# A change to a kernel

A Trainium2 kernel in raw Bass. Each change is traced through the code before it is run; then its result is given, and at the end why.

## The inputs

From the reference program:

~~~python
D_MODEL = 1024
BATCH = 1
SEQ = 256
DEPTH = 2
DEC_BATCH = 8
DEC_SEQ = 4
PAST_LEN = 256
PAGE_SIZE = 128
HEAD_DIM = 64
H_A = 8
H_B = 8
MIX_W_EVEN = (H_A + H_B) * HEAD_DIM
DIL_PATTERNS = ((128, 1), (512, 4), (2048, 16))
WINDOW_MAX = 2048
DIL_Q_BLOCK = 64
SB_Q_BLOCK = 128
SB_BIAS_INIT = -6.0
H_C = 4
DK_C = 128
DV_C = 128
H_D = 16
P_D = 64
N_D = 64
G_D = 4
D_INNER_D = H_D * P_D
CONV_W = 4
CONV_DIM = D_INNER_D + 2 * G_D * N_D
MIX_W_ODD = H_C * DV_C + D_INNER_D
IN_W_ODD = 2 * H_C * DK_C + 2 * H_C * DV_C + D_INNER_D + CONV_DIM + H_D
CHUNK = 64
D_FF = 2816
N_EXPERTS = 8
TOP_K = 2
D_FF_E = 3584
N_EVEN = (DEPTH + 1) // 2
N_ODD = DEPTH // 2
EPS = 1e-6
kernel_name = 'hybrid_dilated_stickbreak_hgrn2_mamba2_step'
~~~

The reference program's inputs, by name, type and shape:

~~~text
x_prompt: float32 [1, 256, 1024]
x_sample: float32 [8, 4, 1024]
cache_win_k: float32 [8, 1, 256, 8, 64]
cache_win_v: float32 [8, 1, 256, 8, 64]
cache_sb_k: float32 [20, 1, 128, 8, 64]
cache_sb_v: float32 [20, 1, 128, 8, 64]
page_table: int32 [8, 2]
state_hgrn: float32 [8, 1, 4, 128, 128]
state_ssm: float32 [8, 1, 16, 64, 64]
state_conv: float32 [8, 1, 3, 1536]
norm_mix_even: float32 [1, 1024]
w_in_even: float32 [1, 1024, 3072]
w_out_even: float32 [1, 1024, 1024]
sb_bias: float32 [1, 8]
norm_ffn_even: float32 [1, 1024]
w1_ffn: float32 [1, 1024, 2816]
w3_ffn: float32 [1, 1024, 2816]
w2_ffn: float32 [1, 2816, 1024]
norm_mix_odd: float32 [1, 1024]
w_in_odd: float32 [1, 1024, 4624]
hgrn_lb_logits: float32 [2, 512]
hgrn_gain: float32 [1, 512]
conv_w: float32 [1, 4, 1536]
conv_b: float32 [1, 1536]
dt_bias: float32 [1, 16]
a_log: float32 [1, 16]
d_skip: float32 [1, 16]
ssm_gain: float32 [1, 1024]
w_out_odd: float32 [1, 1536, 1024]
norm_ffn_odd: float32 [1, 1024]
w_router: float32 [1, 1024, 8]
we1: float32 [1, 8, 1024, 3584]
we3: float32 [1, 8, 1024, 3584]
we2: float32 [1, 8, 3584, 1024]
norm_final: float32 [1024]
~~~

## The kernel

This version passes the check below. Parts that the changes do not touch are left out, as marked.

~~~python
from contextlib import ExitStack
import concourse.bass as bass
import numpy as np
from concourse import mybir
F32 = mybir.dt.float32
F32R = mybir.dt.float32r
I32 = mybir.dt.int32
ALU = mybir.AluOpType
ACT = mybir.ActivationFunctionType
AX = mybir.AxisListType.X
P = 128
D = 1024
DC = D // P
TP = 256
NB, NT = 8, 4
TS = NB * NT
T = TP + TS
TILES = ((0, P), (P, P), (TP, TS))
# ... lines 19 to 27 left out
NE = 8
FE = 3584
FEC = FE // P
EPS = 1e-6
# ... lines 32 to 35 left out
CAP = 96
# ... lines 37 to 48 left out
VEC = {"norm_mix_even": 0, "norm_ffn_even": 8, "norm_mix_odd": 16, "norm_ffn_odd": 24, "norm_final": 32,
# ... lines 50 to 127 left out
    at, out = 0, {}
# ... lines 129 to 135 left out
    def up(self, by=1):
        self.total += by
        return self.sem, by
    def at(self, n):
        assert self.base + n > 0
        return self.sem, self.base + n
    def all(self):
        return self.sem, self.total
class Kernel:
# ... lines 145 to 150 left out
        self.ps = ctx.enter_context(nc.psum_tensor("ps", [P, 8, 512], F32))
# ... lines 152 to 158 left out
    def sb(self, ctx, name, shape, dt=F32):
        return ctx.enter_context(self.nc.sbuf_tensor(name, shape, dt))
# ... lines 161 to 171 left out
    def count(self, name):
        if name not in self.counts:
            self.counts[name] = Count(self.ctx.enter_context(self.nc.semaphore(name)))
        return self.counts[name]
# ... lines 176 to 179 left out
    def warm(self, pe, bank, times):
        for _ in range(times):
            pe.matmul(self.ps[:, bank, 0:T], self.const("ident"), self.ones_wide[:, :], start=True, stop=True)
    def const(self, name):
        a, b = self.core_at[name]
        return self.core[:, a:b]
# ... lines 186 to 200 left out
    def slot(self, n, how, width):
# ... lines 202 to 204 left out
        if how == "rows":
            return flat[:, 0:width * D].rearrange("p (k n) -> p k n", k=width)
        return flat.rearrange("p (k w n) -> p k w n", k=DC, w=2)
    def stream(self, sp, upto):
        for n in range(self.issued, min(upto, len(self.blocks))):
# ... lines 210 to 214 left out
            if how == "pair":
                for w, name in enumerate(("w1_ffn", "w3_ffn")):
                    part = self.ins[name][0].rearrange("(k p) n -> p k n", p=P)[:, :, 256 * src:256 * src + 256]
                    sp.dma_start(dst[:, :, w, :], part).then_inc(*loaded.up(16))
            else:
                sp.dma_start(dst, src).then_inc(*loaded.up(16))
            self.landed[n] = loaded.sem, loaded.total
            self.issued = n + 1
    def arrived(self, n):
        return self.landed[n]
def stage_load(k, bias, bias8, pages):
    nc, ins = k.nc, k.ins
    START = k.core_at["ones"][1]
    assert k.core_at["ident"] == (0, P) and START == 2 * P
    with ExitStack() as s:
        tok = k.sb(s, "tok", [P, 3, D])
# ... lines 231 to 237 stand in the diff
                sp.dma_start(k.core[:, 0:START], ins["core_tables"][:, 0:START]).then_inc(*const_in.up(16))
                sp.dma_start(tok[:, 0:2, :], ins["x_prompt"][0].rearrange("(t p) d -> p t d", p=P)).then_inc(*x_in.up(16))
                sp.dma_start(tok[0:TS, 2, :], ins["x_sample"].rearrange("b t d -> (b t) d")).then_inc(*x_in.up(16))
                k.stream(sp, 1)
                sp.dma_start(k.core[:, START:], ins["core_tables"][:, START:]).then_inc(*k.count("tables_in").up(16))
                sp.dma_start(k.attn[:, :], ins["attn_tables"]).then_inc(*k.count("tables_in").up(16))
                sp.dma_start(pages[:, :], ins["page_table"].rearrange("b j -> (b j)").unsqueeze(0)).then_inc(*k.count("pages_in").up(16))
                sp.dma_start(bias8[:, :], ins["sb_bias"].rearrange("a h -> h a")).then_inc(*k.count("bias_in").up(16))
                sp.dma_start(bias[:, :], ins["sb_bias"].broadcast_to([P, 8])).then_inc(*k.count("bias_in").up(16))
            @block.scalar
# ... lines 248 to 256 stand in the diff
                for _ in range(WARM):
                    pe.matmul(k.ps[:, 6, 0:T], k.ones_wide[:, 0:P], k.ones_wide[:, :], start=True, stop=True)
                pe.wait_ge(*const_in.at(16))
# ... lines 260 to 267 stand in the diff
                        mm = pe.transpose(k.ps[:, 1 + c % 4, a:a + n], tok[0:n, i, P * c:P * c + P], ident[0:n, 0:n])
# ... lines 269 to 284 stand in the diff
    def square(self, act, c):
        act.activation(self.k.act[:, c, :], self.k.residual[:, c, :], ACT.Square).then_inc(*self.squared.up())
    def sum(self, pe, c):
        pe.wait_ge(*self.squared.at(c + 1))
        pe.matmul(self.k.ps[:, 0, 0:T], self.k.const("ones"), self.k.act[:, c, :], start=c == 0, stop=c == DC - 1)
    def sums(self, pe):
        for c in range(DC):
            self.sum(pe, c)
# ... lines 293 to 298 stand in the diff
    def roots(self, act, split=None):
# ... lines 300 to 309 stand in the diff
                    split.round_pieces(act, c)
                act.wait_ge(*self.normed.at(c + 1))
                act.copy(self.parts[0][:, c, :], self.k.act[:, c, :]).then_inc(*self.rounded.up())
    def apply(self, dve):
        k, parts = self.k, self.parts
# ... lines 315 to 322 stand in the diff
                                     ALU.mult, ALU.mult).then_inc(*self.normed.up())
            if parts and c >= 1:
                take_rest(c - 1)
        if parts:
            take_rest(DC - 1)
    def await_chunk(self, pe, c):
        pe.wait_ge(*(self.rest if self.parts else self.normed).at(c + 1))
def parts_of(k, s, tag, chunks):
    return [k.sb(s, f"x{n}{tag}", [P, chunks, T], F32R) for n in ("_hi", "_lo")]
class Joined:
    def __init__(self, *bufs):
        self.bufs = list(bufs)
    def __getitem__(self, at):
        p, c, cols = at
        for buf in self.bufs:
# ... lines 338 to 349 left out
        at = slice(2 * n, 2 * n + 2)
# ... lines 351 to 356 left out
class GroupNorm:
    def __init__(self, k, x, rs):
        self.k, self.x, self.rs = k, x, rs
        self.rooted, self.scaled = k.count("root"), k.count("out")
    def roots(self, act):
        act.activation(self.rs, self.rs, ACT.Ln).then_inc(*self.rooted.up())
        act.wait_ge(*self.rooted.at(1))
        act.activation(self.rs, self.rs, ACT.Exp, scale=-0.5).then_inc(*self.rooted.up())
    def scale(self, dve, j):
# ... lines 366 to 368 left out
class Split:
# ... lines 370 to 377 left out
    def start(self):
        for h, (n, _, _, _) in enumerate(self.halves):
# ... lines 380 to 391 left out
    def start_products(self, pe, norm, x, tiles, done):
        self.k.warm(pe, 7, 6)
        pe.wait_ge(*norm.mean.at(1))
# ... lines 395 to 401 left out
        for h in range(2):
            pe.wait_ge(*self.lo_done.at(h + 1))
            for n, (out, _, lo) in enumerate(tiles[h]):
# ... lines 405 to 414 left out
        n, first, raw, _ = self.halves[h]
# ... lines 416 to 426 left out
    def products(self, pe, out, h, cols, rows, x, first, last, source=None):
        hi, lo = self.view(self.hi, h), self.view(self.lo, h)
        for c, r in enumerate(rows):
# ... lines 430 to 434 left out
        for c, r in enumerate(rows):
            mm = pe.matmul(out, lo[:, c, cols], x[0][:, r, :], start=False, stop=last and c == len(rows) - 1)
        return mm
def gemm(k, tag, first, widths, x, copy_out, by_vector=False, upto=None, load_more=None, gain=None):
    done, out = k.count("product_done"), (k.count("even_out"), k.count("odd_out"))
    halves = [(first + n, j == 0, k.slot(first + n, "cols", w)[:, :, 256 * j:256 * j + 256], (DC, 256))
              for n, w in enumerate(widths) for j in range(w // 256)]
    chunks = 2 * len(halves)
    with ExitStack() as s:
        sp_ = Split(k, s, tag, halves, lambda h: done.at(2 * h + 2), pieces=gain is not None)
        norm = Norm(k, s, gain, x) if gain else None
        source = None if norm else x
        x = x if norm else x.parts
        squares = Squares(k)
# ... lines 449 to 503 left out
class RouterHead:
# ... lines 505 to 513 left out
        self.junk = work[:, 512:1024]
        self.gain, self.gains_in = k.const("head_pair"), k.count("x_in")
        at = k.core_at["ssd_past"][0]
# ... lines 517 to 522 left out
    def load(self, sp):
        k = self.k
        sp.dma_start(self.wr, k.ins["w_router"][0].rearrange("(c p) e -> p c e", p=P)).then_inc(*self.wr_in.up(16))
        sp.dma_start(self.gain, k.ins["norm_ffn_odd"][0].unsqueeze(0).broadcast_to([P, D])).then_inc(*self.gains_in.up(16))
        sp.dma_start(self.last_gain, k.ins["norm_final"].unsqueeze(0).broadcast_to([P, D])).then_inc(*self.gains_in.up(16))
# ... lines 528 to 534 left out
    def weigh(self, dve):
        gain = self.k.vec[:, VEC["norm_ffn_odd"]:VEC["norm_ffn_odd"] + DC].unsqueeze(2).broadcast_to([P, DC, NE])
# ... lines 537 to 539 left out
        dve.tensor_tensor(self.wr, self.wr, gain, ALU.mult).then_inc(*self.weighted.up())
# ... lines 541 to 577 left out
    def square(self, act, i, u):
        n = TILES[i][1]
        return act.activation(self.junk[0:n, :], self.turned_at(i, u), ACT.Square, accum_out=self.sums[0:n, u, i:i + 1])
    def take(self, act):
# ... lines 582 to 585 left out
        squared = self.k.count("squared")
        for u in range(2):
            act.wait_ge(*self.turned.at(u + 1))
            for i in range(3 - u):
                if u or i:
                    act.wait_ge(*squared.at(3 * u + i))
                self.square(act, i, u).then_inc(*squared.up())
# ... lines 593 to 611 left out
def gemm_rows(k, tag, first, total, x, source=None, norm=None, head=None):
# ... lines 613 to 616 left out
    last = len(halves) - 1
    with ExitStack() as s:
# ... lines 619 to 623 left out
        squares = Squares(k)
        with k.stage() as block:
# ... lines 626 to 665 left out
            def _(dve):
# ... lines 667 to 675 left out
                for m in range(DC):
                    dve.wait_ge(*half_done.at(last + m + 1))
# ... lines 678 to 700 left out
def stage_attention(k, qkv, v_tokens, k_tokens, keys, bias, bias8, pages):
# ... lines 702 to 705 left out
    with ExitStack() as s:
# ... lines 707 to 724 left out
        scored, taken, z_ready, exped, shifted, weighed, turned, copied, mixed, out = (k.count(n) for n in (
# ... lines 726 to 732 left out
        vals_in, pages_in, bias_in, biased, zeroed = (k.count(n) for n in ("vals_in", "pages_in", "bias_in", "row_bias", "zeroed"))
# ... lines 734 to 737 left out
        with k.stage() as block:
# ... lines 739 to 778 left out
            def _(pe):
                ident = k.const("ident")
# ... lines 781 to 801 left out
                def turn(i):
# ... lines 803 to 806 left out
                    if i >= 1:
                        pe.wait_ge(*copied.at(i))
                    if i >= 3:
                        pe.wait_ge(*copied_late.at(sum(steps[n][1] for n in range(i))))
# ... lines 811 to 817 left out
                def mix(i):
                    m, t, g = steps[i]
                    pe.wait_ge(*copied.at(i + 1))
                    if t:
                        pe.wait_ge(*copied_late.at(sum(steps[n][1] for n in range(i + 1))))
                    if i >= 1:
                        pe.wait_ge(*out.at(i))
                    for kt, j in [(kt, j) for pair in ((0, 2), (1, 3)) for kt in range(t + 1) for j in pair]:
                        h, r = 2 * (4 * m + 2 * g + j % 2) + j // 2, HD * (j // 2)
                        mm = pe.matmul(k.ps[r:r + HD, 4, P * (j % 2):P * (j % 2) + P],
                                       v_tokens[:, kt, HD * h:HD * h + HD], probT[:, kt, j, :], start=kt == 0, stop=kt == t,
                                       skip_group_check=True)
# ... lines 830 to 863 left out
                def mix_s(u):
# ... lines 865 to 868 left out
                    pe.matmul(k.ps[:, 7, :], probTs[0:TS, 2, :], v_tokens[0:TS, 2, at:at + 512], start=True, stop=False,
                              skip_group_check=True)
# ... lines 871 to 1060 left out
            def _(act):
# ... lines 1062 to 1088 left out
                def exps(i):
# ... lines 1090 to 1094 left out
                    if m == 0:
                        if i >= 2:
                            act.wait_ge(*turned.at(i - 1))
                        for j in range(4):
                            ins = act.activation(prob[:, i % 2, j, 0:W], z[:, i % 2, j, 0:W], ACT.Exp, bias=stat[:, i % 2, j:j + 1],
                                                 accum_out=stat[:, i % 2, 4 + j:5 + j])
                        ins.then_inc(*exped.up())
                    else:
# ... lines 1103 to 1107 left out
                        act.activation(ss, ss, ACT.Ln, bias=1.0).then_inc(*exped.up())
                def stick(i):
                    if i < N_STEPS and steps[i][0] == 1:
                        W = P * (steps[i][1] + 1)
                        act.wait_ge(*shifted.at(i - first_new_key + 1))
                        act.activation(prob[:, i % 2, :, 0:W], z[:, i % 2, :, 0:W], ACT.Exp).then_inc(*weighed.up())
                def take_turned(i):
# ... lines 1115 to 1117 left out
                    act.copy(probT[:, 0, :, :], k.ps[:, 2, :].rearrange("p (h n) -> p h n", h=4)).then_inc(*copied.up())
# ... lines 1119 to 1123 left out
                def exps_s(u):
# ... lines 1125 to 1127 left out
                    if u < 2:
                        act.activation(probs[:, :], zs[:, :], ACT.Exp, bias=stats[:, 0:1], accum_out=stats[:, 1:2]).then_inc(*exped_s.up())
                    else:
                        then(act.activation(softs[:, :], zs[:, :], ACT.Abs))
                        then(act.activation(softs[:, :], softs[:, :], ACT.Exp, scale=-1.0))
                        act.activation(softs[:, :], softs[:, :], ACT.Ln, bias=1.0).then_inc(*exped_s.up())
                def stick_s(u):
                    if u >= 2:
                        act.wait_ge(*shifted_s.at(u - 1))
                        act.activation(probs[:, :], zs[:, :], ACT.Exp).then_inc(*weighed_s.up())
# ... lines 1138 to 1175 left out
def stage_ffn_up(k, x, hidden_hi, hidden_lo):
    first = 8
    pair_done, gated, made, rounded, rest = (k.count(n) for n in ("pair_done", "gated", "hidden_made", "rounded", "rest"))
# ... lines 1179 to 1181 left out
    with ExitStack() as s:
# ... lines 1183 to 1186 left out
        with k.stage() as block:
# ... lines 1188 to 1213 left out
            def _(act):
                norm.roots(act, sp_)
                for m in range(FC):
# ... lines 1217 to 1219 left out
                    act.activation(gate[m % 2][:, :], k.ps[:, 2 * (m % 4), 0:T], ACT.Silu).then_inc(*gated.up())
# ... lines 1221 to 1224 left out
            def _(dve):
# ... lines 1226 to 1231 left out
                for m in range(FC):
# ... lines 1233 to 1237 left out
                    dve.wait_ge(*gated.at(m + 1))
# ... lines 1239 to 1245 left out
def stage_in_odd(k, x, proj, conv_in, conv_in_s, dt, xc, hg, dta, par):
# ... lines 1247 to 1268 left out
    with ExitStack() as s:
# ... lines 1270 to 1274 left out
        with k.stage() as block:
# ... lines 1276 to 1328 left out
            def _(act):
# ... lines 1330 to 1332 left out
                def tap(c):
                    act.activation(outs(c), conv_in_s[:, c, :, 0:NT], ACT.Identity, scale=w(0, c), bias=bias(c)).then_inc(*first_tap.up())
                    act.activation(outp(c), conv_in[:, c, 0:TP], ACT.Identity, scale=w(0, c), bias=bias(c)).then_inc(*first_tap.up())
# ... lines 1336 to 1338 left out
                def extra(g):
                    if g == 3:
                        act.wait_ge(*lb_max.at(1))
                        act.activation(lb[:, 4:12], lb[:, 4:12], ACT.Exp).then_inc(*lb_exp.up())
                        act.wait_ge(*par_in.at(48))
                        act.activation(par[:, 3:4], par[:, 1:2], ACT.Exp).then_inc(*a_ready.up())
# ... lines 1345 to 1352 left out
                    if g == 8:
# ... lines 1354 to 1356 left out
                        act.activation(u[:, :], u[:, :], ACT.Ln, bias=1.0).then_inc(*log_ready.up())
                    if g == 9:
                        await_chunks(act, range(F_, F_ + 4))
                        act.activation(keep, f, ACT.Sigmoid, scale=-1.0).then_inc(*sigmoids.up())
                        act.wait_ge(*sigmoids.at(1))
                        act.activation(f, f, ACT.Sigmoid).then_inc(*sigmoids.up())
                    if g == 12:
                        act.wait_ge(*diffed.at(2))
                        act.activation(wend[:, :], wend[:, :], ACT.Exp).then_inc(*ended.up())
                    if g == 13:
                        act.wait_ge(*forget.at(1))
                        act.activation(f, f, ACT.Ln).then_inc(*logged.up())
# ... lines 1369 to 1383 left out
            def _(dve):
# ... lines 1385 to 1400 left out
                def extra(g):
# ... lines 1402 to 1434 left out
                    if g == 15:
# ... lines 1436 to 1440 left out
                        dve.tensor_copy(dta["last"][:, :, 0:3], conv_in[:, :, TP:TP + 3]).then_inc(*dve_step.up())
                        dve.tensor_copy(dta["last"][:, :, 3:27].rearrange("p c (b r) -> p c b r", r=3), conv_in_s[:, :, :, NT:NT + 3])\
# ... lines 1443 to 1460 left out
def stage_hgrn(k, proj, hg, mixed_out, dt, dta, par):
# ... lines 1462 to 1465 left out
    dtt, at_s, last = dta["tok"], dta["tok_s"], dta["last"]
# ... lines 1467 to 1470 left out
    with ExitStack() as s:
# ... lines 1472 to 1503 left out
        with k.stage() as block:
# ... lines 1505 to 1530 left out
            def _(dve):
# ... lines 1532 to 1542 left out
                def scale(l):
# ... lines 1544 to 1573 left out
                for l in range(7):
# ... lines 1575 to 1577 left out
                    if l == 0:
                        dve.wait_ge(*n_["decays"].at(1))
                        dve.wait_ge(*n_["zeroed"].at(1))
# ... lines 1581 to 1593 left out
                for n, dst in enumerate((prompt_of(rs)[:, 0:512], prompt_of(rs)[:, 512:1024], sample_of(rs))):
                    dve.wait_ge(*n_["sum"].at(n + 1))
                    dve.tensor_scalar(dst, k.ps[:, 3 + n, 0:dst.shape[1]], 1.0 / P, EPS, ALU.mult, ALU.add).then_inc(*n_["mean"].up())
                add_state(6)
                add_state(7)
                dve.wait_ge(*n_["gated"].at(4))
                dve.wait_ge(*n_["root"].at(2))
# ... lines 1601 to 1607 left out
            def _(pool):
                pool.memset(q_own[:, :, :], 0.0).then_inc(*n_["zeroed"].up())
            @block.scalar
            def _(act):
                def level_exp(l):
                    x = X2[l % 2]
                    if levels[l] < 64:
                        act.wait_ge(*n_["diff"].at(2 * l + 2))
                        x = x[:, :, 0:span(levels[l])]
                        act.activation(x, x, ACT.Exp).then_inc(*n_["level_exp"].up())
# ... lines 1618 to 1628 left out
                def scale_state(i):
                    hf, c = i // 4, i % 4
                    for b in range(4 * hf, 4 * hf + 4):
                        last = NT * b + NT - 1
# ... lines 1633 to 1640 left out
                act.activation(eg[:, :, :], g[:, :, TP:T], ACT.Exp).then_inc(*n_["decays"].up())
# ... lines 1642 to 1645 left out
                act.activation(kd[:, :, TP:T], kd[:, :, TP:T], ACT.Exp).then_inc(*n_["exp"].up())
# ... lines 1647 to 1652 left out
                for c in range(4):
                    act.mul(gate[:, c, :], gate[:, c, :], k.vec[:, 48 + c:49 + c]).then_inc(*n_["gated"].up())
# ... lines 1655 to 1678 left out
                for n, dst in enumerate((prompt_of(sq)[:, 0:512], prompt_of(sq)[:, 512:1024], sample_of(sq))):
                    act.wait_ge(*n_["y_dot"].at(n + 1))
                    act.activation(dst, k.ps[:, n, 0:dst.shape[1]], ACT.Square).then_inc(*n_["sq"].up())
                act.wait_ge(*n_["mean"].at(3))
                act.activation(rs[:, :, :], rs[:, :, :], ACT.Ln).then_inc(*n_["root"].up())
                act.wait_ge(*n_["root"].at(1))
                act.activation(rs[:, :, :], rs[:, :, :], ACT.Exp, scale=-0.5).then_inc(*n_["root"].up())
# ... lines 1686 to 1695 left out
            def _(pe):
                ident = k.const("ident")
                tile = lambda x, c, i: x[:, c, P * i:P * i + P]
                def samples_dot(bank, at, x1, x2):
                    for c in range(4):
                        mm = pe.matmul(k.ps[TS * c:TS * c + TS, bank, at:at + P], x1[:, c, TP:T], x2[:, :, TP:T], start=True, stop=True,
                                       skip_group_check=True)
# ... lines 1703 to 1787 left out
                pe.matmul(k.ps[:, 2, 0:P], from_state[:, :], ident, start=False, stop=True).then_inc(*n_["y_dot"].up())
                sq = X2[0]
                for n, src in enumerate((prompt_of(sq)[:, 0:512], prompt_of(sq)[:, 512:1024], sample_of(sq))):
                    pe.wait_ge(*n_["sq"].at(n + 1))
                    pe.matmul(k.ps[:, 3 + n, 0:src.shape[1]], k.const("ones"), src, start=True, stop=True).then_inc(*n_["sum"].up())
                state_samples(6)
                state_samples(7)
                pe.wait_ge(*n_["mean"].at(3))
# ... lines 1796 to 1801 left out
                for m, src in enumerate((dta["acum"], dt, dta["wend"])):
                    for i in range(2):
                        pe.transpose(k.ps[:, 7, 48 * i + 16 * m:48 * i + 16 * m + 16], src[:, P * i:P * i + P], ident[0:HM, 0:HM])
                    for w in range(4):
                        pe.matmul(k.ps[TS * w:TS * w + TS, 7, 96 + 16 * m:112 + 16 * m], src[:, TP:T], ident[0:HM, 0:HM], start=True, stop=True,
                                  skip_group_check=True)
# ... lines 1808 to 1815 left out
def stage_ssd(k, proj, xc, dta, mixed_out, source):
# ... lines 1817 to 1819 left out
    with ExitStack() as s:
# ... lines 1821 to 1858 left out
        with k.stage() as block:
# ... lines 1860 to 1872 left out
            def _(pe):
                ident = k.const("ident")
                def y_prompt(j):
# ... lines 1876 to 1881 left out
                    for u in range(2):
                        mm = pe.matmul(k.ps[half(u), bank, P:TP], xt[:, 1, half(2 * j + u)], m[:, u, TP:TP + P], start=False, stop=True,
                                       skip_group_check=True)
# ... lines 1885 to 1916 left out
                for j in range(8):
                    mm = pe.matmul(k.ps[quarter(j % 4), 0, P * (j // 4):P * (j // 4) + P], xc[:, j, TP:T], ident, start=True, stop=True,
                                   skip_group_check=True)
                mm.then_inc(*n_["tokens_turned"].up())
                pe.wait_ge(*x_taken.at(2))
                for j in range(8):
                    mm = pe.matmul(k.ps[quarter(j % 4), 1, P * (j // 4):P * (j // 4) + P], xc[:, 8 + j // 4, TP:T], ident, start=True, stop=True,
                                   skip_group_check=True)
# ... lines 1925 to 1932 left out
                for q in range(4):
                    for J in range(2):
                        r = half(q // 2)
                        mm = pe.matmul(k.ps[quarter(q), 3 + q // 2, TS * J:TS * J + TS], xc[r, 8 + J, TP:T], xc[r, 10 + J, TP:T], start=True, stop=True,
                                       skip_group_check=True)
# ... lines 1938 to 1981 left out
                for g in range(4):
# ... lines 1983 to 1985 left out
                    mm.then_inc(*n_["sum"].up())
            @block.vector
            def _(dve):
# ... lines 1989 to 2005 left out
                def decay_state(j):
                    at = state[:, :, slot(j), :]
                    last = ebc[:, j, NT - 1:TS:NT].unsqueeze(2).broadcast_to([P, NB, 64])
                    dve.tensor_tensor(at, at, last, ALU.mult).then_inc(*dve_step.up())
# ... lines 2010 to 2028 left out
                for n in range(2):
                    r = half(n)
                    dve.tensor_tensor(gms[r, :, :], k.ps[r, 3 + n, 0:2 * TS].rearrange("p (J t) -> p J t", J=2),
                                      k.const("ssd_past_s")[r, :].unsqueeze(1).broadcast_to([64, 2, TS]), ALU.mult).then_inc(*n_["cb_copied"].up())
                score(1)
                dve.wait_ge(*n_["zeroed"].at(1))
# ... lines 2035 to 2086 left out
                for g in range(4):
                    dve.wait_ge(*n_["sum"].at(g + 1))
                    dve.tensor_scalar(rs[:, g, :], k.ps[:, 1 + g, 0:T], 1.0 / 256, EPS, ALU.mult, ALU.add).then_inc(*n_["mean"].up())
            @block.gpsimd
            def _(pool):
                pool.memset(c_own[:, :, :], 0.0).then_inc(*n_["zeroed"].up())
            @block.scalar
            def _(act):
                def decay(j):
# ... lines 2096 to 2107 left out
                    act.activation(d[:, :, :], d[:, :, :], ACT.Exp, scale=-1.0).then_inc(*n_["exp"].up())
# ... lines 2109 to 2111 left out
                def square(j):
                    act.wait_ge(*n_["scaled"].at(j + 1 + (j >= 4)))
                    act.activation(dta["sq"][:, j, 0:TP], mixed_out[:, first_out + j, 0:TP], ACT.Square).then_inc(*n_["sq"].up())
# ... lines 2115 to 2128 left out
                act.activation(ebc[:, :, :], ebc[:, :, :], ACT.Exp).then_inc(*n_["ebc_exp"].up())
                act.wait_ge(*diff_s.at(1))
                act.activation(decs[:, :, :, :], decs[:, :, :, :], ACT.Exp, scale=-1.0).then_inc(*exp_s.up())
# ... lines 2132 to 2151 left out
                act.activation(dta["sq"][:, 0:8, TP:T], mixed_out[:, first_out:first_out + 8, TP:T], ACT.Square).then_inc(*n_["sq"].up())
# ... lines 2153 to 2166 left out
    at = r % DOWN_SLOTS
# ... lines 2168 to 2174 left out
def stage_experts(k, moe, head):
    UP, DOWN = 32, 14
# ... lines 2177 to 2181 left out
    with ExitStack() as s:
# ... lines 2183 to 2186 left out
        tail = k.sb(s, "tail_rows", [TS, D])
        stat = k.sb(s, "row_stat", [P, 3, 2])
        tok = k.sb(s, "xn_tokens", [P, 3, D])
        rows = [head.rows[0], head.rows[1], tail[:, :]]
        first = [tok[0:n, i, :] for i, (_, n) in enumerate(TILES)]
        slots = k.sb(s, "slots", [P, CAP])
        at_first = k.sb(s, "at_first", [P, 3, CAP])
        rstd = k.sb(s, "rstd_tokens", [P, 3])
# ... lines 2195 to 2210 left out
        at_slot = spare[:, D:D + 768].rearrange("p (u i s) -> p u i s", u=2, i=3)
        token_home = spare[:, D + 768:D + 768 + 12 * GROUPS].rearrange("p (u i n) -> p u i n", u=2, i=3)
# ... lines 2213 to 2215 left out
        head.junk = spare[:, 800:800 + 512]
        k.pad_to(s, k.up_at)
        up_ring = moe["up_ring"] = k.sb(s, "up_ring", [P, UP_SLOTS, UP_COLS])
        down_ring = moe["down_ring"] = k.sb(s, "down_ring", [P, DOWN_SLOTS, 2 * D])
        second = [up_ring[0:n, i, 0:D] for i, (_, n) in enumerate(TILES)]
# ... lines 2221 to 2225 left out
        vals_in, rows_in, added, squared, ready, rooted, done, stored = (k.count(x) for x in (
            "vals_in", "rows_in", "residual_added", "squared", "mean", "root", "normed", "stored"))
        summed, copied, averaged, inverted, exp_in, exped, ranked, counted, slotted, found = (k.count(x) for x in (
            "summed", "copied", "scaled", "weighed", "diff", "exped", "ranked", "past_placed", "slotted", "found"))
        half_x, tabled, xn_made, dve_step = (k.count(x) for x in ("placed", "taps", "tokens_copied", "dve_step"))
        cleared, zeros_in, diagonal, spread, own_made, combined = (k.count(x) for x in (
            "zeroed", "kv_stored", "turned_s", "mixed_s", "masked_s", "mixed"))
        def n_before_last(eng):
            return eng.value_load(table[0:1, ITEMS + 1:ITEMS + 2], min_val=NE - 1, max_val=MAX_ITEMS - 1)
        def homes_of(i):
            n = TILES[i][1]
# ... lines 2237 to 2239 left out
        with k.stage() as block:
            xn_in = stored.at(48)
            @block.sync
            def _(sp):
                def free_up(i, b):
                    sp.wait_ge(up_used, i * UP + (b - UP_SLOTS + 2))
                def free_down(i, r):
                    sp.wait_ge(down_used, i * DOWN + (r + 1))
# ... lines 2248 to 2251 left out
                def downs(i, e, blocks):
                    for r in blocks:
                        free_down(i, r)
                        load_down(k, sp, moe, e, r)
# ... lines 2256 to 2261 left out
                late = range(DOWN_SLOTS, DOWN)
# ... lines 2263 to 2271 left out
                e_next = expert(1)
                starts_of_next(0, e_next, range(1))
                downs(0, e, late)
                starts_of_next(0, e_next, range(1, UP_SLOTS))
                last = n_before_last(sp)
                with sp.Fori(1, last) as i:
                    e, e_next = expert(i), expert(i + 1)
                    ups(i, e, range(UP_SLOTS, UP))
                    downs(i, e, range(DOWN_SLOTS))
                    starts_of_next(i, e_next, range(1))
                    downs(i, e, late)
                    starts_of_next(i, e_next, range(1, UP_SLOTS))
                def take_rows(u, dst, landed):
                    for i, (a, n) in enumerate(TILES):
                        sp.dma_start(dst[i], moe["y_dram"].ap()[T * u + a:T * u + a + n, :]).then_inc(*landed.up(16))
                e = slice(NE - 1, NE)
                ups(last, e, range(UP_SLOTS, UP))
                downs(last, e, range(DOWN))
                sp.wait_ge(y_stored, last * 48)
                take_rows(0, first, vals_in)
                sp.wait_ge(up_used, last * UP + (UP + 1))
                take_rows(1, second, rows_in)
                for i, (a, n) in enumerate(TILES):
                    sp.wait_ge(*done.at(i + 1))
                    dst = k.outs[0][0, a:a + n, :] if i < 2 else k.outs[1].rearrange("b t d -> (b t) d")
                    sp.dma_start(dst, rows[i]).then_inc(*stored.up(16))
                sp.wait_ge(*stored.at(96))
            @block.gpsimd
            def _(pool):
                pool.sem_inc(up_used, 1)
                pool.sem_inc(down_used, DOWN_SLOTS)
                pool.sem_inc(silu_done, 1)
                pool.sem_inc(mult_done, 1)
                pool.sem_inc(hid_turned, 1)
                pool.wait_ge(*tabled.at(1))
                last = n_before_last(pool)
                with pool.Fori(0, last) as i:
# ... lines 2309 to 2323 left out
            def _(pe):
                def item(i, opening=False):
                    pe.wait_ge(xg_ready, i + 1)
                    for n in range(2):
                        for w in range(2):
                            pe.wait_ge(mult_done if w else silu_done, i * 2 + (n + 1))
                            for c in range(DC):
# ... lines 2331 to 2333 left out
                                for g in range(3):
                                    for q in range(4):
                                        mm = pe.matmul(k.ps[32 * q:32 * q + 32, 3 * w + g, 0:FW], xg[:, c, g, :], block_of[:, q, :],
                                                       start=c == 0, stop=c == DC - 1, skip_group_check=True)
# ... lines 2338 to 2343 left out
                    for r in range(DOWN):
# ... lines 2345 to 2348 left out
                        for j in range(2):
                            for g in range(3):
                                for q in range(4):
                                    mm = pe.matmul(k.ps[32 * q:32 * q + 32, 6 + g // 2, 256 * (g % 2):256 * (g % 2) + 256],
                                                   hidT[:, 2 * r + j, g, :], block_of[:, j, 256 * q:256 * q + 256],
                                                   start=r == 0 and j == 0 and g != 1, stop=r == DOWN - 1 and j == 1, skip_group_check=True)
# ... lines 2355 to 2362 left out
                def spread_homes():
                    pe.wait_ge(*diagonal.at(2))
                    for i, (_, n) in enumerate(TILES):
                        mm = pe.matmul(homes_of(i), k.const("ones")[0:n, :], at_slot[0:n, :, i, 0:n], start=i != 1, stop=True, skip_group_check=True)
                    mm.then_inc(*spread.up())
                def combine():
                    pe.wait_ge(*own_made.at(6))
                    pe.wait_ge(y_copied, last + 1)
                    pe.wait_ge(item_taken, last + 2)
                    for i, (a, n) in enumerate(TILES):
# ... lines 2373 to 2379 left out
                for i in range(3):
                    for e in range(i + 1):
                        mm = pe.matmul(k.ps[:, 1, NE * i:NE * i + NE], k.const("ones") if e < i else k.const("before"), chosen[:, e, :],
                                       start=e == 0, stop=e == i)
                mm.then_inc(*ranked.up())
                for i in range(3):
                    mm = pe.matmul(k.ps[:, 7, 32:32 + NE], k.const("ones"), chosen[:, i, :], start=i == 0, stop=i == 2)
                mm.then_inc(*counted.up())
                k.warm(pe, 2, 2)
                pe.wait_ge(*slotted.at(3))
                for g in range(3):
                    for i, (_, n) in enumerate(TILES):
                        if g == 0 and i != 1:
                            pe.wait_ge(*copied.at(3 + i // 2))
                        by_quarter = rows[i][0:n, :].rearrange("p (c q r) -> p q c r", c=DC, q=4)
                        for q in range(4):
                            out = k.ps[32 * q:32 * q + 32, (0, 2, 3)[g], 0:256].rearrange("p (c r) -> p c r", c=DC)
                            mm = pe.matmul(out, at_first[0:n, i, GROUP * g:GROUP * g + GROUP], by_quarter[:, q, :, :],
                                           start=i == 0, stop=i == 2, skip_group_check=True)
# ... lines 2399 to 2403 left out
                last = n_before_last(pe)
                with pe.Fori(NE - 2, last) as i:
                    item(i)
                item(last)
                combine()
            @block.vector
            def _(dve):
# ... lines 2411 to 2418 left out
                ones = k.ones_wide[:, 0:CAP]
                then(dve.tensor_tensor_scan(slots[:, :], ones, ones, 0.0, ALU.mult, ALU.add))
# ... lines 2421 to 2427 left out
                for i in range(3):
                    dve.tensor_scalar(at_first[:, i, :], slots[:, :], spot0[:, i:i + 1], rstd[:, i:i + 1], ALU.is_equal, ALU.mult)                       .then_inc(*slotted.up())
# ... lines 2430 to 2472 left out
                for i, (_, n) in enumerate(TILES):
                    for q in range(4):
                        quarter = lambda a: a.rearrange("p (c q r) -> p q c r", c=DC, q=4)[:, q, :, :]
                        dve.scalar_tensor_tensor(tok[0:n, i, 256 * q:256 * q + 256].rearrange("p (c r) -> p c r", c=DC), quarter(rows[i][0:n, :]),
                                                 rstd[0:n, i:i + 1], quarter(head.gain[0:n, :]), ALU.mult, ALU.mult).then_inc(*xn_made.up())
# ... lines 2478 to 2491 left out
                ident = k.const("ident").unsqueeze(1).broadcast_to([P, 3, P])
                dve.tensor_tensor(at_slot[:, 0, :, :], ident, home[:, 1, :].unsqueeze(2).broadcast_to([P, 3, P]), ALU.mult).then_inc(*diagonal.up())
                dve.tensor_tensor(at_slot[:, 1, :, :], ident, moe["gate"][:, 1, :].unsqueeze(2).broadcast_to([P, 3, P]), ALU.mult).then_inc(*diagonal.up())
# ... lines 2495 to 2514 left out
                last = n_before_last(dve)
# ... lines 2516 to 2537 left out
                def mean(j):
                    n = TILES[j][1]
                    dve.wait_ge(*squared.at(j + 1))
                    dve.tensor_scalar(stat[0:n, j, 0:1], stat[0:n, j, 0:1], 1.0 / D, EPS, ALU.mult, ALU.add).then_inc(*ready.up())
                def scale(j):
# ... lines 2543 to 2556 left out
            def _(act):
                head.square(act, 2, 1).then_inc(*summed.up())
                act.copy(tail[:, 0:512], head.turned_at(2, 0)).then_inc(*copied.up())
                act.wait_ge(*averaged.at(1))
                act.activation(rstd[:, :], rstd[:, :], ACT.Ln).then_inc(*inverted.up())
                act.wait_ge(*inverted.at(1))
                act.activation(rstd[:, :], rstd[:, :], ACT.Exp, scale=-0.5).then_inc(*inverted.up())
                for i in range(3):
                    act.copy(rows[i][:, 512:D], head.turned_at(i, 1)).then_inc(*copied.up())
                act.wait_ge(*exp_in.at(1))
                act.activation(gate[:, :, :], gate[:, :, :], ACT.Exp).then_inc(*exped.up())
                for i, (a, n) in enumerate(TILES):
                    act.wait_ge(*xn_made.at(4 * i + 4))
                    act.dma_start(moe["xn_dram"].ap()[a:a + n, :], tok[0:n, i, :]).then_inc(*stored.up(16))
# ... lines 2571 to 2579 left out
                def copy_y(i):
                    act.wait_ge(down_used, i * DOWN + (DOWN + DOWN_SLOTS))
                    act.copy(y[:, 0:2, :], k.ps[:, 6, :].rearrange("p (g d) -> p g d", g=2)).then_inc(y_copied, 1)
                    act.copy(y[:, 2, :], k.ps[:, 7, 0:256]).then_inc(item_taken, 1)
                last = n_before_last(act)
# ... lines 2585 to 2591 left out
                def square(j):
                    n = TILES[j][1]
                    act.wait_ge(*added.at(6 + j + 1))
                    act.activation(first[j], rows[j], ACT.Square, accum_out=stat[0:n, j, 0:1]).then_inc(*squared.up())
                def root(j):
                    n = TILES[j][1]
                    act.wait_ge(*ready.at(j + 1))
                    act.activation(stat[0:n, j, 1:2], stat[0:n, j, 0:1], ACT.Ln).then_inc(*rooted.up())
                    act.wait_ge(*rooted.at(2 * j + 1))
                    act.activation(stat[0:n, j, 1:2], stat[0:n, j, 1:2], ACT.Exp, scale=-0.5).then_inc(*rooted.up())
# ... lines 2602 to 2696 left out
~~~

## The check

Each version is built for the chip and then run in the instruction-level simulator with its race detector on. The run must end, and the outputs must be finite and agree with the reference within bounds. A version can fail by a data race, a semaphore race, a deadlock, NaN or inf, wrong values, a read of memory that it has not written, or a refusal by the build. The simulator fills memory that was never written with NaN and refuses most reads of bytes that still belong to an earlier tile. The race detector takes semaphore waits and drains, with what follows from them, as order. Queue order serves between TensorE's matmuls and transposes, except in the row-tile case below; on another engine it does not order a compute instruction's write after an earlier compute instruction's read, whatever the distance. It also counts as data races, when nothing orders them, two engines on one PSUM bank and 32-partition quadrant, reads included; two matmuls from different row tiles of one tiling mode into one bank and quadrant; and two Pool instructions in which different Q7 cores both read or both write the same 16 partitions, the cores being counted from each operand's start partition. A wait on an engine's compute instruction covers its earlier compute instructions. Most reads of SBUF or PSUM bytes last written under another tensor's name are refused, padding included.

## Change 1, to the kernel above

~~~diff
--- before.py
+++ after.py
@@ -231,7 +231,10 @@
         rows = k.sb(s, "rows", [P, P])
         const_in, vec_in, x_in = k.count("const_in"), k.count("vec_in"), k.count("x_in")
         turned, copied = k.count("turned"), k.count("copied")
-        squares = Squares(k)
+        squared, mean, root, diagonal = (k.count(n) for n in ("squared", "mean", "root", "gated"))
+        rstd = k.sb(s, "rstd_tokens_even", [P, 3])
+        diag = k.sb(s, "rstd_diagonal", [P, 3, P])
+        junk = k.act[:, :, :].rearrange("p c t -> p (c t)")
         with k.stage() as block:
             @block.sync
             def _(sp):
@@ -248,9 +251,17 @@
             def _(act):
                 act.dma_start(rows[0:NVEC, :], ins["vectors"]).then_inc(*vec_in.up(16))
                 act.preload_act_table_set(LOG_EXP)
-                for c in range(DC):
-                    act.wait_ge(*copied.at(c + 1))
-                    squares.square(act, c)
+                act.wait_ge(*k.count("zeroed").at(2))
+                act.wait_ge(*x_in.at(32))
+                for i, (_, n) in enumerate(TILES):
+                    if i == 2:
+                        act.wait_ge(*squared.at(1))
+                    act.activation(junk[0:n, D * (i % 2):D * (i % 2) + D], tok[0:n, i, :], ACT.Square, accum_out=rstd[0:n, i:i + 1])\
+                       .then_inc(*squared.up())
+                act.wait_ge(*mean.at(1))
+                act.activation(rstd[:, :], rstd[:, :], ACT.Ln).then_inc(*root.up())
+                act.wait_ge(*root.at(1))
+                act.activation(rstd[:, :], rstd[:, :], ACT.Exp, scale=-0.5).then_inc(*root.up())
             @block.tensor
             def _(pe):
                 pe.wait_ge(*k.count("zeroed").at(1))
@@ -260,8 +271,6 @@
                 ident = k.const("ident")
                 pe.wait_ge(*x_in.at(32))
                 for c in range(DC):
-                    if c >= 2:
-                        squares.sum(pe, c - 2)
                     if c >= 4:
                         pe.wait_ge(*copied.at(c - 3))
                     for i, (a, n) in enumerate(TILES):
@@ -269,16 +278,25 @@
                     mm.then_inc(*turned.up())
                 pe.wait_ge(*vec_in.at(16))
                 pe.transpose(k.ps[:, 5, 0:NVEC], rows[0:NVEC, :], ident[0:NVEC, 0:NVEC]).then_inc(*turned.up())
-                squares.sum(pe, DC - 2)
-                squares.sum(pe, DC - 1)
+                k.warm(pe, 6, 3)
+                pe.wait_ge(*diagonal.at(1))
+                for i, (a, n) in enumerate(TILES):
+                    pe.matmul(k.ps[:, 0, a:a + n], k.const("ones")[0:n, :], diag[0:n, i, 0:n], start=i == 0, stop=True, skip_group_check=True)
             @block.vector
             def _(dve):
                 dve.memset(k.ones_wide[:, :], 1.0).then_inc(*k.count("zeroed").up())
+                dve.memset(rstd[:, :], 0.0).then_inc(*k.count("zeroed").up())
                 for c in range(DC):
                     dve.wait_ge(*turned.at(c + 1))
                     dve.tensor_copy(k.residual[:, c, :], k.ps[:, 1 + c % 4, 0:T]).then_inc(*copied.up())
                 dve.wait_ge(*turned.at(DC + 1))
                 dve.tensor_copy(k.vec[:, :], k.ps[:, 5, 0:NVEC]).then_inc(*copied.up())
+                dve.wait_ge(*squared.at(3))
+                dve.tensor_scalar(rstd[:, :], rstd[:, :], 1.0 / D, EPS, ALU.mult, ALU.add).then_inc(*mean.up())
+                dve.wait_ge(*root.at(2))
+                dve.wait_ge(*const_in.at(16))
+                dve.tensor_tensor(diag[:, :, :], k.const("ident").unsqueeze(1).broadcast_to([P, 3, P]),
+                                  rstd[:, :].unsqueeze(2).broadcast_to([P, 3, P]), ALU.mult).then_inc(*diagonal.up())
 class Squares:
     def __init__(self, k):
         self.k, self.squared = k, k.count("squared")
@@ -293,6 +311,7 @@
 class Norm:
     def __init__(self, k, s, gain, parts=None):
         self.k, self.gain, self.parts = k, gain, parts
+        self.has_root = gain == "norm_mix_even"
         self.rstd = k.sb(s, f"rstd_{gain}", [P, T])
         self.mean, self.root = k.count("mean"), k.count("root")
         self.normed, self.rounded, self.rest = k.count("normed"), k.count("x_rounded"), k.count("x_rest")
@@ -300,10 +319,11 @@
         rstd = self.rstd[:, :]
         if split:
             split.round_pieces(act, 0)
-        act.wait_ge(*self.mean.at(1))
-        act.activation(rstd, rstd, ACT.Ln).then_inc(*self.root.up())
-        act.wait_ge(*self.root.at(1))
-        act.activation(rstd, rstd, ACT.Exp, scale=-0.5).then_inc(*self.root.up())
+        if not self.has_root:
+            act.wait_ge(*self.mean.at(1))
+            act.activation(rstd, rstd, ACT.Ln).then_inc(*self.root.up())
+            act.wait_ge(*self.root.at(1))
+            act.activation(rstd, rstd, ACT.Exp, scale=-0.5).then_inc(*self.root.up())
         if self.parts:
             for c in range(DC):
                 if c:
@@ -315,8 +335,12 @@
         def take_rest(c):
             dve.wait_ge(*self.rounded.at(c + 1))
             dve.tensor_tensor(parts[1][:, c, :], k.act[:, c, :], parts[0][:, c, :].bitcast(F32), ALU.subtract).then_inc(*self.rest.up())
-        dve.tensor_scalar(self.rstd[:, :], k.ps[:, 0, 0:T], 1.0 / D, EPS, ALU.mult, ALU.add).then_inc(*self.mean.up())
-        dve.wait_ge(*self.root.at(2))
+        if self.has_root:
+            dve.tensor_copy(self.rstd[:, :], k.ps[:, 0, 0:T]).then_inc(*self.root.up())
+            dve.wait_ge(*self.root.at(1))
+        else:
+            dve.tensor_scalar(self.rstd[:, :], k.ps[:, 0, 0:T], 1.0 / D, EPS, ALU.mult, ALU.add).then_inc(*self.mean.up())
+            dve.wait_ge(*self.root.at(2))
         for c in range(DC):
             g = VEC[self.gain] + c
             dve.scalar_tensor_tensor(k.act[:, c, :], k.residual[:, c, :], k.vec[:, g:g + 1], self.rstd[:, :],
~~~

### Trace

1. The hunks in order.
   - stage_load head: `Squares(k)` goes. Counts `squared`, `mean`, `root` and `diagonal` ("gated") arrive, with SBUF `rstd` [P,3], `diag` [P,3,P] and `junk`, a flat view of `k.act`.
   - stage_load ScalarE: per-chunk squares become three row squares of `tok` with accumulators, then Ln and Exp on `rstd`.
   - stage_load TensorE: the `squares.sum` calls into bank 0 go. Added: three warm matmuls to bank 6, a wait on `diagonal`, and three matmuls to bank 0, columns 0:288.
   - stage_load VectorE: a memset of `rstd`, a mean `tensor_scalar`, a `diag` product.
   - Norm.__init__: flag `has_root` for "norm_mix_even".
   - Norm.roots: with the flag, the wait on `mean` and the Ln and Exp are skipped.
   - Norm.apply: with the flag, bank 0 is copied to `rstd`, incrementing `root` instead of `mean`, with a wait for `root` 1.

2. New names and space. `diag` is 3*128*4 = 1536 bytes and `rstd` 12 bytes per partition, which is small growth; the resident total is not printed. `k.act` is [P, DC, T] as used, so the flat view has 8*288 = 2304 columns and `junk` needs 2048. Names `rstd_tokens_even` and `rstd_diagonal` clash with no printed tensor open in this stage.

3. ScalarE squares. Could the accumulator write race with the memset of `rstd`? VectorE increments `zeroed` twice, by the `ones_wide` memset and then the `rstd` memset, and ScalarE does `act.wait_ge(*k.count("zeroed").at(2))`. Both increments come from one engine, so value 2 means the second is done. `tok` is covered by `x_in.at(32)`, both x DMAs. i=0 writes junk 0:1024, i=1 writes 1024:2048, i=2 writes 0:1024 on 32 partitions after `squared.at(1)`. The write-after-write pair is ordered.

4. Unwritten rows. For i=2, n=32, so `rstd[32:128, 2]` keeps the memset's 0. `tensor_scalar` turns that into EPS = 1e-6, Ln gives about -13.8 and Exp(-0.5*) about 1000: finite. `tok[32:128, 2]` is never read. No NaN enters here.

5. The chain between engines. VectorE waits `squared.at(3)`, rewrites `rstd`, increments `mean`; ScalarE waits `mean.at(1)`, runs Ln (root 1), waits `root.at(1)`, runs Exp (root 2); VectorE waits `root.at(2)` and `const_in.at(16)` before reading `ident` and `rstd`. TensorE waits `diagonal.at(1)`. Every read-after-write in the stage has a completion wait.

6. Operands of the `diag` product: `ident` broadcast to [128,3,128] and `rstd` broadcast along the last axis, both SBUF fp32, all starting at partition 0. Legal for VectorE.

7. TensorE into bank 0. Out is `ones[0:n,:].T @ diag[0:n,i,0:n]`, which puts rstd of token a+j in column a+j on all 128 partitions. i=0 has start=True and clears the bank's bits on all four quadrants. i=1 (columns 128:256) and i=2 (256:288) have start=False; their bits are clear, and the Trainium skill's PSUM page says a matmul without first_mm overwrites where the bit is clear. No earlier matmul sits between i=0 and those columns. Does i=2 with K=32 form a row-tile conflict? It starts at row 0, as the full-height ones do; the stage's transposes of `tok[0:n]` with n=128 and then 32 into one bank have that same shape mix. There is no second row tile starting elsewhere, so queue order holds.

8. Removed pieces. The removed ScalarE waits on `copied` protected reads of `k.residual`, which ScalarE no longer makes. The removed `squares.sum` waits on `squared` protected reads of `k.act`, no longer made by TensorE. The transposes keep `copied.at(c - 3)`: at c=4 it waits 1, at c=7 it waits 4, so banks 1 to 4 are still handed over. Bank 5 gets the vectors and bank 6 the warm matmuls, and no other engine touches bank 6 in this stage.

9. Values in the next stage. Before, bank 0 held sums of squares and `apply` made the mean; now it holds finished rstd, and `tensor_copy` to `self.rstd` is the correct counterpart. The copy is followed by `dve.wait_ge(*self.root.at(1))`, so the first `scalar_tensor_tensor` reads settled bytes. ScalarE goes directly to its chunk loop, where `normed.at(c + 1)` holds it back. The values agree with rsqrt(mean + EPS).

10. Who else waits on what `apply` used to increment? `mean` lost its only printed producer in the norm_mix_even stage. Outside Norm there is this printed consumer, in Split: `def start_products(self, pe, norm, x, tiles, done):`, then `self.k.warm(pe, 7, 6)` and `pe.wait_ge(*norm.mean.at(1))`. It has no test on `has_root`, and no hunk alters it.

11. Can stage_load's own `mean` increment satisfy it? `at(n)` returns `self.base + n`. Norm waits for `root.at(1)` and `root.at(2)` afresh for each gain, and those counts continue through one semaphore, so the base must advance between stages; the setting lines are left out. Under that reading, stage_load leaves the total at 1, base becomes 1, and `mean.at(1)` asks for 2. In the has_root branch, the increment is `.then_inc(*self.root.up())`, so `mean` stays at 1.

12. Is `start_products` called for this norm? The call sites are in left-out lines (449 to 503 for `gemm`). `gemm` builds `Split(..., pieces=gain is not None)` and `norm = Norm(k, s, gain, x) if gain else None`. A `gain` given there selects the Norm form, and `start_products` requires a norm, so the fit is strong but not proven. If called, TensorE stops before its first real product: `product_done` never rises, the copies out wait on it, and the stage cannot end. VectorE and ScalarE can finish the norm itself, but nothing from them increments `mean`.

13. Rest of Norm. For the other gains `has_root` is False, and both branches are the old code, increment for increment. The `root` count in the flagged stage is 1 rather than 2; rebasing takes the actual total, and no printed consumer in that stage wants 2.

14. Weighing. The stage_load arithmetic, ordering, PSUM flags and initialisation all close. The remaining fault is the wait on `norm.mean.at(1)` in `start_products`, whose producer moved to `root`; if that method serves the even mixer's projection, it blocks on every schedule. The doubt lies in the unseen call site. The forecast is that the run stops with TensorE waiting for ever in the first projection stage.

Verdict before the run: it deadlocks (chance of passing: 22 in 100).

### Result

The version deadlocked.

~~~text
DeadlockException: Deadlock detected!
simulate(): machine quiescent with 18 timeline(s) still parked — deadlock:
  core 0 I-1014: parked on SemWait { wait: SyncWait { sync_type: semaphore, id: 96, ant_name: Some("barrier_Pool_Activation_PE_DVE_SP_gather"), wait_mode: sem_ge_imm, wait_value: Some(4), wait_reg: None }, receive_overhead_ns: 8 }
  core 0 I-172: parked on SemWait { wait: SyncWait { sync_type: semaphore, id: 118, ant_name: Some("lo_done"), wait_mode: sem_ge_imm, wait_value: Some(4), wait_reg: None }, receive_overhead_ns: 0 }
  core 0 I-194: parked on SemWait { wait: SyncWait { sync_type: semaphore, id: 106, ant_name: Some("mean"), wait_mode: sem_ge_imm, wait_value: Some(2), wait_reg: None }, receive_overhead_ns: 12 }
  core 0 I-877: parked on SemWait { wait: SyncWait { sync_type: semaphore, id: 114, ant_name: Some("product_done"), wait_mode: sem_ge_imm, wait_value: Some(1), wait_reg: None }, receive_overhead_ns: 8 }
  core 0 I-958: parked on SemWait { wait: SyncWait { sync_type: semaphore, id: 114, ant_name: Some("product_done"), wait_mode: sem_ge_imm, wait_value: Some(2), wait_reg: None }, receive_overhead_ns: 7 }
[cut]
~~~

## Trying a fix

Steps 10 to 12 found it: I-194, parked on `mean` for 2, fits the wait in `start_products`; the `product_done` waits for 1 and 2 likely follow. The message is cut. The bank 0 `tensor_copy` must increment `mean`, not `root`, keeping the wait's old meaning.

~~~diff
--- before.py
+++ after.py
@@ -337,6 +337,6 @@
             dve.tensor_tensor(parts[1][:, c, :], k.act[:, c, :], parts[0][:, c, :].bitcast(F32), ALU.subtract).then_inc(*self.rest.up())
         if self.has_root:
-            dve.tensor_copy(self.rstd[:, :], k.ps[:, 0, 0:T]).then_inc(*self.root.up())
-            dve.wait_ge(*self.root.at(1))
+            dve.tensor_copy(self.rstd[:, :], k.ps[:, 0, 0:T]).then_inc(*self.mean.up())
+            dve.wait_ge(*self.mean.at(1))
         else:
             dve.tensor_scalar(self.rstd[:, :], k.ps[:, 0, 0:T], 1.0 / D, EPS, ALU.mult, ALU.add).then_inc(*self.mean.up())
~~~

The copy now raises `mean` to 2, so `start_products` goes on once VectorE has finished reading bank 0, as it did before the change. VectorE waits on the same increment before it uses `self.rstd`. No space or instruction count grows. The remaining risk is a left-out wait on `root` in that stage, or a race or wrong value in the first projection that the deadlock hid; the printed lines show neither. Chance of passing: 90 in 100.

The patched version passed the check.

The pass confirms that moving the increment of the copy from `root` to `mean` ends the deadlock, and it showed no second fault; the patched version was not run on a chip. The patch cures the fault. It adds no instruction, and the row squares, the `diag` product and the skipped Ln and Exp all stay. The tie from the `product_done` waits to `start_products` is inferred from left-out lines.

## Why change 1 failed

A wait needs an increment that reaches its value; the rule comes from the code and the message. Before the change, `dve.tensor_scalar(...)` in `apply` raised `mean` for every gain, and that met the wait in `start_products`. A chip would be harmed too: the Trainium skill's page on hangs names an unsatisfiable semaphore wait as a usual cause.

The trace in hindsight. The forecast of a deadlock was right, and by the right cause. Step 10 decided it, by asking who waits on `mean` outside Norm; the arithmetic of step 11 also holds.

Steps 11 and 12 rested on left-out lines: the setting of the base and the call of `start_products`. The message bears out the first, and likely the second; the pass of the patched version fits both. That version keeps the stage_load hunks, so the conclusion of steps 2 to 8, that they are sound, is borne out by the simulator only.

To carry over. When a change moves an increment from one semaphore to another in one branch of a shared class, look for every wait on the old semaphore, in that class and outside it, and work out the value it asks for with the stage's base added.
